# A change to a kernel

A Trainium2 kernel in raw Bass. Each change is traced through the code before it is run; then its result is given, and at the end why.

## The inputs

From the reference program:

~~~python
D_MODEL = 1024
BATCH = 1
SEQ = 256
DEPTH = 4
N_MIXERS = 3
N_GDN = (DEPTH + 2) // 3
N_SB = (DEPTH + 1) // 3
N_DSA = DEPTH // 3
D_FF = 2816
NORM_EPS = 1e-6
ROPE_THETA = 500000.0
Q_BLOCK = 128
GDN_HEADS = 8
GDN_HEAD_DIM = 128
GDN_DIM = GDN_HEADS * GDN_HEAD_DIM
GDN_CONV = 4
GDN_CHUNK = 64
GDN_IN = 4 * GDN_DIM + 2 * GDN_HEADS
SB_HEADS = 8
SB_HEAD_DIM = 128
SB_DIM = SB_HEADS * SB_HEAD_DIM
DSA_HEADS = 8
DSA_Q_RANK = 384
DSA_KV_RANK = 256
DSA_ROPE_DIM = 32
DSA_NOPE_DIM = 96
DSA_QK_DIM = DSA_ROPE_DIM + DSA_NOPE_DIM
DSA_V_DIM = 128
DSA_IDX_HEADS = 8
DSA_IDX_DIM = 64
DSA_TOPK_MAX = 256
DSA_IN = DSA_Q_RANK + DSA_KV_RANK + DSA_ROPE_DIM + DSA_IDX_DIM + DSA_IDX_HEADS
DEPTH_2 = 2
GLA_HEADS = 4
GLA_DK = 128
GLA_DV = 128
GLA_QK = GLA_HEADS * GLA_DK
GLA_V = GLA_HEADS * GLA_DV
GLA_GATE_RANK = 16
GLA_GATE_NORM = 16.0
GLA_CHUNK = 64
GMLP_GROUPS = 4
GMLP_GROUP_CH = 128
GMLP_WIDTH = GMLP_GROUPS * GMLP_GROUP_CH
GMLP_CHUNK = 128
MOBA_HEADS = 4
MOBA_HD = 128
def setup_inputs(seed=0):
    out = dict(first_inputs(seed))
    for name, value in second_inputs(seed + 1).items():
        if name != "x":
            out[name + "_2"] = value
    return out
def setup_inputs(seed=0):
    import zlib
    import numpy as np
    out = dict(_drawn_inputs(seed))
    spreads = {}
    factors = {'dsa_cq_norm': 3.186,
     'dsa_ckv_norm': 8.0,
     'dsa_kidx_norm': 3.281,
     'b_gate_2': 7.629,
     'gla_norm_w_2': 26.928,
     'gmlp_ln_g_2': 52.31,
     'gmlp_ln_b_2': 50.008,
     'gmlp_b_s_2': 2.996}
    for name, (base, spread) in spreads.items():
        noise = np.random.default_rng([zlib.crc32(name.encode()), seed]).standard_normal(out[name].shape)
        drawn = base * np.exp(spread * noise) if base else spread * noise
        out[name] = jnp.asarray(drawn.astype(out[name].dtype))
    for name, factor in factors.items():
        out[name] = (out[name] * factor).astype(out[name].dtype)
    return out
~~~

## The kernel

This version passes the check below. Parts that the changes do not touch are left out, as marked.

~~~python
from contextlib import ExitStack
import numpy as np
import concourse.bass as bass
from concourse import mybir
ALU = mybir.AluOpType
ACT = mybir.ActivationFunctionType
F32 = mybir.dt.float32
F32R = mybir.dt.float32r
I32 = mybir.dt.int32
AX = mybir.AxisListType.X
P = 128
D = 1024
S = 256
FF = 2816
NEG = -1.0e30
GONE = -3.0e38
RING = 5
AHEAD = 3
PIECE = 2048
SETX = "natural_log_exp_and_others"
C_ID, C_ONE, C_UT, C_SU, C_LS, C_BD, C_BDU, C_G64, C_LI, C_NEG = range(10)
N_MAT = 10
C_ROPE = N_MAT * P
C_INV = C_ROPE + 2 * 48
C_RST = C_INV + 16
C_EPS = C_RST + 256
N_CONST = C_EPS + 2
V_F1, V_MX, V_F2 = 0, 32, 64
V_CONV = 96
V_GDN = V_CONV + 2 * 4 * 24
V_CQ = V_GDN + 2
V_CKV = V_CQ + 3
V_GLA = V_CKV + 2
V_BG = V_GLA + 2
V_BS = V_BG + 8
V_LN = V_BS + 8
V_FN = V_LN + 64
N_VEC = V_FN + 8
R_AL, R_DT, R_KI = 0, 16, 32
N_ROW = 96
# ... lines 41 to 53 left out
        for half, r, at in ((16, 32, 0), (8, 16, 32)):
# ... lines 55 to 67 left out
class Queue:
    def __init__(self, name, sem):
        self.name, self.sem, self.ops, self.n, self.seen = name, sem, [], 0, {}
    def wait(self, *tokens):
        need = {}
        def add(t):
            if isinstance(t, list):
                for u in t:
                    add(u)
            elif t is not None and t[1]:
                need[t[0]] = max(need.get(t[0], 0), t[1])
        add(list(tokens))
        for k, v in need.items():
            if self.seen.get(k, 0) < v:
                self.seen[k] = v
                self.ops.append((None, k, v))
    def __call__(self, fn, *tokens, inc=True):
        self.wait(*tokens)
        if inc:
            self.n += 1
            self.ops.append((fn, self.sem, 1))
            return (self.sem, self.n)
        self.ops.append((fn, None, 0))
        return None
    def last(self):
        return (self.sem, self.n)
    def replay(self, eng):
        for fn, s, v in self.ops:
            if fn is None:
                eng.wait_ge(s, v)
            else:
                ins = fn(eng)
                if s is not None:
                    ins.then_inc(s, v)
class LateTokens(tuple):
    def __new__(cls, held):
        me = super().__new__(cls)
        me.held = held
        return me
    def __getitem__(self, k):
        return self.held[k]
class Prog:
    def __init__(self, nc, ctx, ten):
        self.nc, self.ten = nc, ten
        sem = lambda n: ctx.enter_context(nc.semaphore(n))
# ... lines 113 to 116 left out
        self.psb = [ctx.enter_context(nc.psum_tensor(f"ps{i}", [P, 512], F32)) for i in range(8)]
        self.made = {}
        at = self.base
# ... lines 120 to 141 left out
    def restart(self):
# ... lines 143 to 154 left out
        self.jobs = []
        self.lanes = 1
        self.xt = {}
        self.lt = [None] * 8
        self.rt = None
    def tensor(self, name, shape, dt, at):
        key = (name, at)
        if key not in self.made:
            h = self.nc.alloc_sbuf_tensor_at(f"{name}_{len(self.made)}", shape, dt, offset=at)
            self.made[key] = h[tuple(slice(None) for _ in shape)]
        return self.made[key]
    def alloc(self, name, shape, dt=F32):
        at = self.top
        n = 4
        for k in shape[1:]:
            n *= k
        self.top = at + (n + 31) // 32 * 32
        assert self.top <= self.end, (name, self.top - self.end)
        return self.tensor(name, shape, dt, at)
    def C(self, n, h=None):
        m = self.const[:, n * P:(n + 1) * P]
        if h is None:
            return m
        return m.unsqueeze(1).to_broadcast([P, h, P])
    def fence(self):
        qs = [self.pe, self.act, self.dve, self.pool]
        last = [q.last() for q in qs]
        for q in qs:
            q.wait(*[t for t, o in zip(last, qs) if o is not q and t[1]])
        return [t for t in last if t[1]]
    def soft(self):
        a, d, p = self.act.last(), self.dve.last(), self.pe.last()
        self.act.wait(d, p)
        self.dve.wait(a, p)
    def now(self):
        return [self.pe.last(), self.act.last(), self.dve.last(), self.pool.last()]
    def late_lt(self):
        return LateTokens(self.lt)
    def poll(self, n=1):
        for _ in range(n):
            for job in self.jobs[:self.lanes]:
                try:
                    next(job)
                except StopIteration:
                    self.jobs.remove(job)
    def drain(self):
        while self.jobs:
            self.poll()
    def load(self, dst, src, *tokens):
        i = self.nsmall % len(self.small)
        self.nsmall += 1
        if self.small_n[i]:
            self.sp.wait((self.small[i], self.small_n[i]))
        self.sp.wait(*tokens)
        self.small_n[i] += 16
        s = self.small[i]
        self.sp.ops.append((lambda e: e.dma_start(dst, src), s, 16))
        return (s, self.small_n[i])
    def _load_piece(self, p):
        i = p % RING
        dims, parts = self.pieces[p]
        view = self.view(self.raw[i], dims)
        if p >= RING:
            self.sp.wait(self.done_tok[p - RING])
        for idx, src in parts:
            dst = view[idx] if idx is not None else view
            self.sp.ops.append((lambda e, dst=dst, src=src: e.dma_start(dst, src), self.ring_sems[i], 16))
        n = self.ring_count.get(i, 0) + 16 * len(parts)
        self.ring_count[i] = n
        self.land[p] = (self.ring_sems[i], n)
    @staticmethod
    def view(t, dims):
        n = 1
        for d in dims:
            n *= d
        v = t[:, 0:n]
        if len(dims) == 2:
            v = v.rearrange("p (a b) -> p a b", a=dims[0])
        elif len(dims) == 3:
            v = v.rearrange("p (a b c) -> p a b c", a=dims[0], b=dims[1])
        return v
    def _split_piece(self, p):
        i = p % RING
        n = 1
        for d in self.pieces[p][0]:
            n *= d
        prev = self.done_tok[p - RING] if p >= RING else None
        r, h, l = self.raw[i][:, 0:n], self.hi[i][:, 0:n], self.lo[i][:, 0:n]
        a = self.act(lambda e: e.activation(h, r, ACT.Copy), self.land[p], prev)
        b = self.dve(lambda e: e.tensor_tensor(l, r, h.bitcast(F32), ALU.subtract), self.land[p], a)
        self.split_tok.append([a, b])
    def use(self, dims, parts):
# ... lines 247 to 252 left out
        if p == 0:
            self.ring_count, self.land = {}, {}
        while self.nload < min(len(self.pieces), p + RING) and (self.nload < RING or self.nload - RING < len(self.done_tok)):
            self._load_piece(self.nload)
            self.nload += 1
# ... lines 258 to 261 left out
    def done(self, tok):
        self.done_tok.append(tok)
        if self.pieces is not None and self.nload < len(self.pieces) and self.nload - RING < len(self.done_tok):
            self._load_piece(self.nload)
            self.nload += 1
    def bank(self):
        while self.bank_at % 8 in self.held:
            self.bank_at += 1
        assert len(self.held) < 8
        i = self.bank_at % 8
        self.bank_at += 1
        self.held.add(i)
        return i, self.psb[i], self.bank_free[i]
    def free(self, i, *tok):
        self.bank_free[i] = list(tok)
        self.held.discard(i)
    def projA(self, lhs, ltok, W, c0, n, evac, kts=None, src=None):
        pe = self.pe
        h_, l_ = lhs
        KT = kts
# ... lines 282 to 287 left out
        while k < KT:
            m = min(per, KT - k)
            if src is None:
                v = W[k * P:(k + m) * P, c0:c0 + n].rearrange("(a p) n -> p a n", p=P)
                dims, parts = (m, n), [(None, v)]
            else:
                dims, parts = src(k, m)
            wh, wl, wt = self.use(dims, parts)
            for j in range(m):
                for t in range(2):
                    for s in range(half):
                        b, ps, fr = banks[t][s]
                        o = ps[:, 0:w]
                        xs = slice(t * P, (t + 1) * P)
                        if src is None:
                            r1, r2 = wh[:, j, s * w:(s + 1) * w], wl[:, j, s * w:(s + 1) * w]
                        else:
# ... lines 305 to 311 left out
                        last[t][s] = pe(lambda e, o=o, a=c, r=r1, z=final: e.matmul(o, a, r, start=False, stop=z),
                                        inc=(final or (j == m - 1 and t == 1 and s == half - 1)))
                if (j % 2 or half == 2) and j < m - 1:
                    self.poll()
            self.done(pe.last())
# ... lines 317 to 322 left out
    def projB(self, lhs, ltok, W, c0, nt, evac, KT=8):
# ... lines 324 to 327 left out
        while i < nt:
# ... lines 329 to 334 left out
            for k0 in range(0, KT, 4):
                for q in range(m):
                    o = ps[:, q * S:(q + 1) * S]
                    for k in range(k0, min(KT, k0 + 4)):
# ... lines 339 to 341 left out
                        f, z = k == 0 and q == 0, k == KT - 1
                        pe(lambda e, o=o, a=a1, r=x1, f=f: e.matmul(o, a, r, start=f, stop=False, skip_group_check=True), inc=False)
                        pe(lambda e, o=o, a=a1, r=x2: e.matmul(o, a, r, start=False, stop=False, skip_group_check=True), inc=False)
                        tk = pe(lambda e, o=o, a=a2, r=x1, z=z: e.matmul(o, a, r, start=False, stop=z, skip_group_check=True), inc=z)
                if k0 + 4 >= KT:
                    self.done(pe.last())
# ... lines 348 to 353 left out
    def ac(self, out, in_, func, *tok, scale=1.0, bias=0.0, acc=None):
        return self.act(lambda e: e.activation(out, in_, func, scale=scale, bias=bias, accum_out=acc) if acc is not None
                        else e.activation(out, in_, func, scale=scale, bias=bias), *tok)
    def tt(self, out, a, b, op, *tok, q=None):
        return (q or self.dve)(lambda e: e.tensor_tensor(out, a, b, op), *tok)
    def ts(self, out, a, s1, s2, o0, o1, *tok, q=None):
        if o1 is None:
            return (q or self.dve)(lambda e: e.tensor_scalar(out, a, s1, None, o0), *tok)
        return (q or self.dve)(lambda e: e.tensor_scalar(out, a, s1, s2, o0, o1), *tok)
    def stt(self, out, a, s, b, o0, o1, *tok):
        return self.dve(lambda e: e.scalar_tensor_tensor(out, a, s, b, o0, o1), *tok)
    def cp(self, out, in_, *tok, q=None):
        if q is self.act:
            return self.ac(out, in_, ACT.Copy, *tok)
        return (q or self.dve)(lambda e: e.tensor_copy(out, in_), *tok)
    def mm(self, out, a, b, *tok, start=True, stop=True, inc=True):
        return self.pe(lambda e: e.matmul(out, a, b, start=start, stop=stop), *tok, inc=inc)
    def tr(self, out, a, *tok, inc=True):
        i = self.C(C_ID)
        return self.pe(lambda e: e.transpose(out, a, i), *tok, inc=inc)
    def xT(self, s, src, tok, g, bias=None):
        for k in (4 * s, 4 * s + 2):
            b, ps, fr = self.bank()
            self.pe.wait(fr, tok)
            for j in range(2):
                for t in range(2):
                    tk = self.tr(ps[:, j * S + t * P:j * S + (t + 1) * P], src[:, t, (k + j) * P:(k + j + 1) * P],
                                 inc=(j == 1 and t == 1))
            if bias is None:
# ... lines 383 to 387 left out
            else:
                for j in range(2):
                    y = self.junk[:, j * S:(j + 1) * S]
                    z = self.ts(y, ps[:, j * S:(j + 1) * S], g(k + j), bias(k + j), ALU.mult, ALU.add, tk, self.lt[(k + j + 6) % 8] if k + j >= 2 else None)
                    a = self.ac(self.xh[:, k + j, :], y, ACT.Copy, z)
                    z2 = self.tt(self.xl[:, k + j, :], y, self.xh[:, k + j, :].bitcast(F32), ALU.subtract, a)
                    self.lt[k + j] = [a, z2]
            self.free(b, z)
    def stats(self, s):
        for t in range(2):
            self.sq = self.ac(self.junk[:, :], self.x[:, t, 512 * s:512 * s + 512], ACT.Square, self.xt[t, s],
                              self.act.last(), acc=self.st[:, 2 * s + t:2 * s + t + 1])
    def stats_end(self):
        st = self.st
        z = self.tt(st[:, 4:6], st[:, 0:2], st[:, 2:4], ALU.add, self.sq)
        self.act(lambda e: e.preload_act_table_set(SETX), inc=False)
        a = self.ac(st[:, 6:8], st[:, 4:6], ACT.Ln, z, scale=1.0 / D, bias=self.const[:, C_EPS:C_EPS + 1])
        self.rt = self.ac(st[:, 16:18], st[:, 6:8], ACT.Exp, a, self.dve.last(), scale=-0.5)
    def normed(self, s, gcol):
        self.xT(s, self.x, [self.xt[0, s], self.xt[1, s]], lambda k: self.vec[:, gcol + k:gcol + k + 1])
        self.stats(s)
        if s == 1:
            self.stats_end()
        yield
    def rows_r(self):
        d = self.junk[:, 0:256]
        z = None
        for t in range(2):
            z = self.ts(d[:, t * P:(t + 1) * P], self.C(C_ID), self.st[:, 16 + t:17 + t], None, ALU.mult, None, self.rt, self.sq)
        b, ps, fr = self.bank()
        tk = self.mm(ps[:, 0:256], self.C(C_ONE), d, fr, z)
        a = self.cp(self.rbc[:, :], ps[:, 0:256], tk, self.dve.last(), q=self.act)
        self.free(b, a)
        return a
# ... lines 422 to 424 left out
            def evac(t, _, ps, tk, b, s=s):
                xs = x[:, t, s * 512:(s + 1) * 512]
                if keep is None:
                    z = self.stt(xs, ps, half, xs, ALU.mult, ALU.add, tk, self.xt.get((t, s)))
                else:
                    z = self.stt(xs, xs, keep, ps, ALU.mult, ALU.add, tk, self.xt.get((t, s)))
                self.free(b, z)
                self.xt[t, s] = z
                if nxt == "ln":
                    o = self.st[:, 64 + 12 * t + 6 * s:70 + 12 * t + 6 * s]
                    self.bn = self.dve(lambda e: e.bn_stats(o, xs), z)
# ... lines 436 to 475 left out
        def rest():
            self.xT(1, x, [self.xt[0, 1], self.xt[1, 1]], gf, bf)
            self.rows(1, rt, b)
            yield
        self.jobs.append(rest())
    def rows(self, s, rt, b):
        for t in range(2):
            xs = self.x[:, t, 512 * s:512 * s + 512]
            q = self.pool if t else self.dve
            z = self.tt(xs, xs, self.lrow[:, 0, 512 * s:512 * s + 512], ALU.mult, self.xt[t, s], self.pe.last(), rt, q=q)
            if b is not None:
                z = self.tt(xs, xs, self.lrow[:, 1, 512 * s:512 * s + 512], ALU.add, z, q=q)
            self.xt[t, s] = z
    def rstd(self, xs, n, epsi, out, junk, *tok):
        m = len(xs)
        ss = self.st[:, 0:m]
        for t, xt in enumerate(xs):
            a = self.ac(junk, xt, ACT.Square, *tok, self.act.last(), acc=self.st[:, t:t + 1])
        a = self.ac(self.st[:, 8:8 + m], ss, ACT.Ln, a, scale=1.0 / n, bias=self.const[:, C_EPS + epsi:C_EPS + epsi + 1])
        return self.ac(out, self.st[:, 8:8 + m], ACT.Exp, a, scale=-0.5)
# ... lines 496 to 520 left out
    def ffn(self, wgu, wdn, nxt):
# ... lines 522 to 549 left out
        for c in range(11):
            def src(k, m, c=c):
                v = wgu[k * P:(k + m) * P, :].rearrange("(a p) (u f) -> p a u f", p=P, u=2)
                return (m, 2, 256), [((slice(None), slice(None), u), v[:, :, u, c * 256:(c + 1) * 256]) for u in range(2)]
            toks, slots = [], []
            def evac(t, s, ps, tk, b):
                i = n[0] % 4
                n[0] += 1
                a = self.ac(sg[i][:, :], ps[:, 0:256], ACT.Silu, tk, self.rt, scale=r[:, t:t + 1])
                z = self.stt(hb[i][:, :], ps[:, 256:512], r[:, t:t + 1], sg[i][:, :], ALU.mult, ALU.mult, a, tk, rd[i])
                self.free(b, z)
                toks.append(z)
                slots.append(i)
            self.projA((self.xh, self.xl), self.late_lt(), wgu, 0, 512, evac, kts=8, src=src)
            pend.append((c, toks, slots))
            flush(1)
        def rest():
            flush(0)
            yield
        self.jobs.append(rest())
        self.tail((hh, hl), LateTokens(hts), wdn, 22, 0.5, nxt)
    def gdn(self, i, w_in, w_out, nxt):
# ... lines 572 to 594 left out
        X = (self.xh, self.xl)
        bat = []
        def evba(a0, m, ps, tk, b):
            a = self.cp(baT[:, :], ps, tk, fe, q=self.act)
            self.free(b, a)
            bat.append(a)
# ... lines 601 to 655 left out
        def silu(t0):
            v = qkv[:, t0:t0 + 8, :]
            a = self.ac(v, v, ACT.Silu, ct[t0 // 2:t0 // 2 + 4])
            for k in range(8):
                qt[t0 + k] = a
# ... lines 661 to 668 left out
        def slot():
            return free.pop(0)
        def give(s, *t):
            free.append((s, [u for u in t if u is not None]))
        qn = [None] * 16
        at = {"keD": [None, None], "kraw": [None, None], "qd": [None, None]}
        def norms():
            def mean(hp):
                v = qkv[:, 2 * hp:2 * hp + 2, :].rearrange("p a b -> p (a b)")
                s1, f1 = slot()
                sq = s1[:, :, :].rearrange("p a b -> p (a b)")
                a = self.ac(sq, v, ACT.Square, f1, qt[2 * hp])
                return v, s1, sq, a
            def root(v, s1, sq, a):
                b, ps, fr = self.bank()
                tk = self.mm(ps[:, :], C(C_ONE), sq, a, fr)
                a = self.ac(sq, ps[:, :], ACT.Ln, tk, bias=self.const[:, C_EPS:C_EPS + 1])
                self.free(b, a)
                return self.ac(sq, sq, ACT.Exp, a, scale=-0.5)
# ... lines 688 to 741 left out
        TT = qkv[:, 16:24, :].rearrange("p a (c d) -> p (a c) d", c=2)
        Ls = [None] * 4
        def prepare(g):
# ... lines 745 to 759 left out
            for h in range(4):
                gcol = GC[:, t, h0 + h:h0 + h + 1]
                z2 = self.ts(d2[:, h, :], ps[:, h * P:(h + 1) * P], gcol, 0.0, ALU.subtract, ALU.min, tk, f2)
            e2 = self.ac(d2[:, :, :], d2[:, :, :], ACT.Exp, z2)
            if t == 0:
                for h in range(4):
                    z2 = self.tt(KE[:, 0, h0 + h:h0 + h + 1], ps[:, h * P + 127:h * P + 128], GC[:, 0, h0 + h:h0 + h + 1], ALU.subtract, tk)
                self.free(b, z2)
                at["keD"][g] = self.ac(KE[:, 1, h0:h0 + 4], KE[:, 0, h0:h0 + 4], ACT.Exp, z2)
            else:
                er, f3 = slot()
                ert = self.ac(er[:, :, :], ps[:, :].rearrange("p (a b) -> p a b", a=4), ACT.Exp, tk, f3, z2)
                self.free(b, ert, z2)
            yield
            while qn[8 + h0 + 3] is None:
# ... lines 775 to 804 left out
        def mm4(lh, rh, *tok):
            b, ps, fr = self.bank()
            for h in range(4):
                tk = self.mm(ps[:, h * P:(h + 1) * P], lh[:, h, :], rh[:, h, :], fr, *tok, inc=(h == 3))
            return b, ps[:, :].rearrange("p (a b) -> p a b", a=4), tk
        def tr4(a_, *tok):
            b, ps, fr = self.bank()
            for h in range(4):
                tk = self.tr(ps[:, h * P:(h + 1) * P], a_[:, h, :], fr, *tok, inc=(h == 3))
            return b, ps[:, :].rearrange("p (a b) -> p a b", a=4), tk
        def keepit(bpt, eng):
            b, ps, tk = bpt
            s, f = slot()
            z = self.cp(s[:, :, :], ps, tk, f, q=eng)
            self.free(b, z)
            return s, z
        def addto(bpt, base, bt_, op=ALU.add):
            b, ps, tk = bpt
            s, f = slot()
            if op is ALU.add:
                z = self.tt(s[:, :, :], ps, base, ALU.add, tk, bt_, f)
            else:
                z = self.stt(s[:, :, :], ps, -1.0, base, ALU.mult, ALU.add, tk, bt_, f)
            self.free(b, z)
            return s, z
# ... lines 830 to 904 left out
        def chain(g):
            yield from prepare(g)
            yield from inverse(g)
# ... lines 908 to 910 left out
        def apply(g):
            while ttk[g] is None or at["kraw"][g] is None:
                yield
            h0 = 4 * g
# ... lines 915 to 982 left out
        self.projB(X, lt, w_in, 2048, 8, ev(16))
        self.lanes = 3
        zt = []
        def evz(s0):
            def f(t, s, ps, tk, b):
                a = self.ac(zs[:, t, s0 * 512:(s0 + 1) * 512], ps, ACT.Copy, tk, rin, self.rt, scale=r[:, t:t + 1])
                self.free(b, a)
                zt.append(a)
            return f
# ... lines 992 to 998 left out
        for j in range(8):
            free.append((self.tensor(f"sx{j}", [P, 4, P], F32, self.at_xT + 2048 * j), [done]))
        self.lanes = 5
        self.drain()
        self.lanes = 1
        self.tail((oh, ol), LateTokens(hts), w_out, 8, 1.0, nxt)
    def sba(self, w_in, w_out, nxt):
        C = self.C
        self.soft()
        NB = 7
# ... lines 1009 to 1019 left out
        def ev(first):
            def f(a0, m, ps, tk, b):
                if not rb:
                    rb.append(self.rows_r())
                a0 += first
                i = ps.rearrange("p (a b) -> p a b", a=m)
                a = self.stt(qk[:, a0:a0 + m, :], i, float(P) ** -0.5 if a0 < 8 else 1.0,
                             self.rbc[:, :].unsqueeze(1).to_broadcast([P, m, S]), ALU.mult, ALU.mult, tk, fe, rb[0])
                self.free(b, a)
                qt[a0 // 2] = a
            return f
# ... lines 1031 to 1035 left out
        def scores(h):
            z_, e_, l_, m_ = bufs[h % NB]
            b, ps, fr = self.bank()
            self.pe.wait(fr, qt[h // 2], qt[4 + h // 2])
            self.mm(ps[:, 0:256], qk[:, 8 + h, 0:P], qk[:, h, :], inc=False)
            tk = self.mm(ps[:, 256:384], qk[:, 8 + h, P:256], qk[:, h, P:256])
            zt[h] = self.cp(z_, ps[:, 0:384], tk, e_free[h % NB], q=self.act)
            self.free(b, zt[h])
            d = self.stt(e_, z_, -1.0, z_, ALU.mult, ALU.max, zt[h], e_free[h % NB])
            a = self.ac(e_, e_, ACT.Exp, d, scale=-1.0)
            et[h] = self.ac(l_, e_, ACT.Ln, a, bias=1.0)
        def plus(h):
            z_, e_, l_, m_ = bufs[h % NB]
            d = self.stt(m_, z_, 0.0, l_, ALU.max, ALU.add, et[h])
            self.tt(m_[:, 0:P], m_[:, 0:P], C(C_SU), ALU.mult, d)
            mt[h] = self.tt(m_[:, 256:384], m_[:, 256:384], C(C_SU), ALU.mult, d)
        def sums(h):
            z_, e_, l_, m_ = bufs[h % NB]
            b, ps, fr = self.bank()
            self.pe.wait(fr, mt[h])
            self.mm(ps[:, 0:256], self.C(C_LI), m_[:, 0:256], stop=False, inc=False)
            self.mm(ps[:, P:256], self.C(C_ONE), m_[:, 256:384], start=False, inc=False)
            tk = self.mm(ps[:, 256:384], self.C(C_LI), m_[:, 256:384])
            d = self.tt(e_, z_, ps[:, 0:384], ALU.subtract, tk)
            self.free(b, d)
            d = self.ts(e_, e_, 0.0, None, ALU.min, None, d)
            a = self.ac(e_, e_, ACT.Exp, d)
            vt_[h] = a
        def future(h):
            z_, e_, l_, m_ = bufs[h % NB]
            self.tt(e_[:, 0:P], e_[:, 0:P], C(C_SU), ALU.mult, vt_[h])
            vt_[h] = self.tt(e_[:, 256:384], e_[:, 256:384], C(C_SU), ALU.mult, vt_[h])
        def values(h):
            z_, e_, l_, m_ = bufs[h % NB]
            d = vt_[h]
            b, ps, fr = self.bank()
            self.pe.wait(fr, d, vt[h // 4])
            self.mm(ps[:, 0:256], v[:, 0, h * P:(h + 1) * P], e_[:, 0:256], stop=False, inc=False)
            tk = self.mm(ps[:, P:256], v[:, 1, h * P:(h + 1) * P], e_[:, 256:384], start=False)
            a = self.ac(oh[:, h, :], ps[:, 0:256], ACT.Copy, tk)
            z = self.tt(ol[:, h, :], ps[:, 0:256], oh[:, h, :].bitcast(F32), ALU.subtract, a, tk)
            self.free(b, z)
            ht.extend([a, z])
            e_free[h % NB] = [tk]
        def heads():
            for n in range(9):
                while n < 8 and (qt[n // 2] is None or n - held[1] >= NB):
                    yield
                    if held[1] < n - 1 and len(vt[held[1] // 4]) == 2:
# ... lines 1085 to 1104 left out
        X = (self.xh, self.xl)
# ... lines 1106 to 1109 left out
            def evv(t, s, ps, tk, b, s0=s0):
                z = self.ac(v[:, t, s0 * 512:(s0 + 1) * 512], ps, ACT.Copy, tk, fe, self.rt, scale=r[:, t:t + 1])
                self.free(b, z)
                vt[s0].append(z)
            self.projA(X, lt, w_in, 2048 + 512 * s0, 512, evv, kts=8)
        self.drain()
        self.tail((oh, ol), ht, w_out, 8, 1.0, nxt)
    def attention(self, qT, kT, v, mask, heads, scale, oh, ol, o0, toks, ht):
        sb = [self.alloc(f"ats{j}", [P, 384])[:, :] for j in range(4)]
        pb = [self.alloc(f"atp{j}", [P, 384])[:, :] for j in range(2)]
# ... lines 1120 to 1122 left out
        def scores(h):
            s_ = sb[h % 4]
            b, ps, fr = self.bank()
            self.pe.wait(fr, toks)
            self.mm(ps[:, 0:P], qT[:, h, 0:P], kT[:, h, 0:P], inc=False)
            tk = self.mm(ps[:, P:384], qT[:, h, P:256], kT[:, h, :])
            c = sm[:, 8 * h:8 * h + 8]
            z1 = self.stt(s_[:, 0:P], ps[:, 0:P], scale, mask(0), ALU.mult, ALU.add, tk, s_free[h % 4])
            z2 = self.stt(s_[:, P:384], ps[:, P:384], scale, mask(1), ALU.mult, ALU.add, tk)
            self.free(b, z2)
            self.dve(lambda e: e.tensor_reduce(c[:, 0:1], s_[:, 0:P], AX, ALU.max, negate=True), z1)
            z = self.dve(lambda e: e.tensor_reduce(c[:, 1:2], s_[:, P:384], AX, ALU.max, negate=True), z2)
            self.ac(s_[:, 0:P], s_[:, 0:P], ACT.Exp, z, bias=c[:, 0:1], acc=c[:, 2:3])
            et[h] = self.ac(s_[:, P:384], s_[:, P:384], ACT.Exp, z, bias=c[:, 1:2], acc=c[:, 3:4])
        def scale_rows(h):
            s_, c = sb[h % 4], sm[:, 8 * h:8 * h + 8]
            z = self.dve(lambda e: e.reciprocal(c[:, 4:6], c[:, 2:4]), et[h])
            self.ts(s_[:, 0:P], s_[:, 0:P], c[:, 4:5], None, ALU.mult, None, z)
            nt[h] = self.ts(s_[:, P:384], s_[:, P:384], c[:, 5:6], None, ALU.mult, None, z)
        def turn(h):
            s_ = sb[h % 4]
            b, ps, fr = self.bank()
            self.pe.wait(fr, nt[h])
            self.tr(ps[:, 0:P], s_[:, 0:P], inc=False)
            self.tr(ps[:, P:256], s_[:, P:256], inc=False)
            tk = self.tr(ps[:, 256:384], s_[:, 256:384])
            s_free[h % 4] = tk
            pt[h] = self.cp(pb[h % 2], ps[:, 0:384], tk, p_free[h % 2], q=self.act)
            self.free(b, pt[h])
        def values(h):
            p_ = pb[h % 2]
            b, ps, fr = self.bank()
            self.pe.wait(fr, pt[h])
            self.mm(ps[:, 0:256], v[:, 0, h * P:(h + 1) * P], p_[:, 0:256], stop=False, inc=False)
            tk = self.mm(ps[:, P:256], v[:, 1, h * P:(h + 1) * P], p_[:, 256:384], start=False)
            a = self.ac(oh[:, o0 + h, :], ps[:, 0:256], ACT.Copy, tk)
            z = self.tt(ol[:, o0 + h, :], ps[:, 0:256], oh[:, o0 + h, :].bitcast(F32), ALU.subtract, a, tk)
            self.free(b, z)
            ht.extend([a, z])
            p_free[h % 2] = tk
        for n in range(heads + 4):
            if 3 <= n < heads + 3:
                turn(n - 3)
            if n >= 4:
                values(n - 4)
            if n < heads:
                scores(n)
            if 1 <= n < heads + 1:
                scale_rows(n - 1)
            yield
    def rope(self, v, cos, sin, half, tmp, *tok):
        n = v.shape[1]
        cb = cos.unsqueeze(1).to_broadcast([P, n, half])
        sb = sin.unsqueeze(1).to_broadcast([P, n, half])
        x1, x2 = v[:, :, 0:half], v[:, :, half:2 * half]
        t = [tmp[:, j] for j in range(4)]
        self.tt(t[0], x1, cb, ALU.mult, *tok, self.dve.last())
        self.tt(t[1], x2, sb, ALU.mult, *tok)
        self.tt(t[2], x2, cb, ALU.mult, *tok)
        z = self.tt(t[3], x1, sb, ALU.mult, *tok)
        self.tt(x1, t[0], t[1], ALU.subtract, z)
        return self.tt(x2, t[2], t[3], ALU.add, z)
    def headsT(self, src, n, dst, tok, scale=None):
        out = []
        for h in range(0, n, 2):
            b, ps, fr = self.bank()
            self.pe.wait(fr, tok)
            for j in range(2):
                for t in range(2):
                    tk = self.tr(ps[:, j * S + t * P:j * S + (t + 1) * P], src[:, t, (h + j) * P:(h + j + 1) * P],
                                 inc=(j == 1 and t == 1))
            q = self.act if h % 4 else None
            z = self.cp(dst[:, h:h + 2, :], ps[:, :].rearrange("p (a b) -> p a b", a=2), tk, q=q)
            self.free(b, z)
            out.append(z)
        return out
    def dsa(self, W, w_uq, w_qidx, w_uk, w_uv, w_out, nxt):
        C, st, cst = self.C, self.st, self.const
        self.soft()
        self.top = self.scr
        A1 = self.alloc("dqT", [P, 8, S])
        A2 = self.alloc("dkT", [P, 8, S])
        A3 = self.alloc("dv", [P, 2, D])
        A4 = self.alloc("dq", [P, 2, D])
        msk = self.alloc("dmsk", [P, 384])
        late = self.top
        pj = self.alloc("dpj", [P, 2, 744])
        cqh = self.alloc("cqh", [P, 5, S], F32R)
        cql = self.alloc("cql", [P, 5, S], F32R)
        qi = self.alloc("dqi", [P, 2, 512])
        qiT = self.alloc("dqiT", [P, 4, S])
        rt_ = self.alloc("drt", [P, 4, 8, 16])
        sc = self.alloc("dsc", [P, 384])
        rl = [self.alloc(f"drl{j}", [P, 384]) for j in range(2)]
        wk = self.alloc("dwk", [P, 384])
        lt = self.late_lt()
        fe = self.now()
        r = st[:, 16:18]
        pt = {0: [], 1: []}
        at = {}
        def evp(n, c0, w):
            def f(t, s, ps, tk, b):
                o = pj[:, t, c0:c0 + w]
                z = self.ac(o, ps, ACT.Copy, tk, fe, self.rt, scale=r[:, t:t + 1])
                self.free(b, z)
                pt[n].append(z)
            return f
        junk = A1[:, 0:2, :].rearrange("p a b -> p (a b)")
        ropes = [cst[:, C_ROPE + 48 * t:C_ROPE + 48 * (t + 1)] for t in range(2)]
        kix = A2[:, 0:2, :].rearrange("p a (b c) -> p a b c", b=2)
        kix2 = A2[:, 2:4, :]
        def square(n, c0, w, tok):
            for t in range(2):
                a = self.ac(junk[:, 0:w], pj[:, t, c0:c0 + w], ACT.Square, tok, self.act.last(), acc=st[:, 20 + 2 * n + t:21 + 2 * n + t])
            return self.ac(st[:, 28 + 2 * n:30 + 2 * n], st[:, 20 + 2 * n:22 + 2 * n], ACT.Ln, a, scale=1.0 / w, bias=cst[:, C_EPS:C_EPS + 1])
        def normq():
            a = square(0, 0, 384, pt[0])
            a = self.ac(st[:, 36:38], st[:, 28:30], ACT.Exp, a, scale=-0.5)
            yield
            for t in range(2):
                v = pj[:, t, 0:384]
                z = self.ts(v, v, st[:, 36 + t:37 + t], None, ALU.mult, None, a)
            yield
            at["cq"] = self.toT([pj[:, t, 0:384] for t in range(2)], z, cqh, cql, 3, g=lambda k: self.vec[:, V_CQ + k:V_CQ + k + 1])
            yield
        def normk():
            a = square(1, 384, 256, pt[1])
            a = square(2, 672, 64, pt[1])
            a = self.ac(st[:, 38:42], st[:, 30:34], ACT.Exp, a, scale=-0.5)
            yield
            for t in range(2):
                v = pj[:, t, 384:640]
                zc = self.ts(v, v, st[:, 38 + t:39 + t], None, ALU.mult, None, a)
                v = pj[:, t, 672:736]
                z = self.stt(v, v, st[:, 40 + t:41 + t], self.row[:, R_KI:R_KI + 64], ALU.mult, ALU.mult, a)
            yield
            at["ck"] = self.toT([pj[:, t, 384:640] for t in range(2)], zc, cqh, cql, 2, g=lambda k: self.vec[:, V_CKV + k:V_CKV + k + 1], k0=3)
            z0 = self.dve(lambda e: e.memset(kix, 0.0), fe)
            yield
            for t in range(2):
                q = ropes[t]
                z = self.rope(pj[:, t, 640:672].unsqueeze(1), q[:, 0:16], q[:, 16:32], 16, rt_[:, :, 0:1, :], z)
                z = self.rope(pj[:, t, 672:736].unsqueeze(1), q[:, 32:40], q[:, 40:48], 8, rt_[:, :, 0:1, 0:8], z)
                self.cp(kix[:, t, 0, 0:64], pj[:, t, 672:736], z, z0)
                z = self.cp(kix[:, t, 1, 64:128], pj[:, t, 672:736], z, z0)
            at["k"] = z
            yield
            self.ts(pj[:, 0, 736:744], pj[:, 0, 736:744], float(8 ** -0.5 * 64 ** -0.5), None, ALU.mult, None, pt[1])
            at["w"] = self.ts(pj[:, 1, 736:744], pj[:, 1, 736:744], float(8 ** -0.5 * 64 ** -0.5), None, ALU.mult, None, pt[1])
            b, ps, fr = self.bank()
            for eo in range(2):
                for t in range(2):
                    tk = self.tr(ps[:, eo * S + t * P:eo * S + (t + 1) * P], kix[:, t, eo, :], fr, z, inc=(eo == 1 and t == 1))
            at["kT"] = self.cp(kix2, ps[:, :].rearrange("p (a b) -> p a b", a=2), tk, fe)
            self.free(b, at["kT"])
            yield
        X = (self.xh, self.xl)
        self.projA(X, lt, W, 0, 384, evp(0, 0, 384), kts=8)
        self.jobs.append(normq())
        self.projA(X, lt, W, 384, 360, evp(1, 384, 360), kts=8)
        self.drain()
        self.jobs.append(normk())
        qtk, qik = [], []
        def evi(t, s, ps, tk, b):
            z = self.cp(qi[:, t, :], ps, tk, fe, q=self.act)
            self.free(b, z)
            qik.append(z)
        self.projA((cqh, cql), at["cq"], w_qidx, 0, 512, evi, kts=3)
        def turn_index():
            for t in range(2):
                q = ropes[t]
                z = self.rope(qi[:, t, :].rearrange("p (h d) -> p h d", h=8), q[:, 32:40], q[:, 40:48], 8, rt_[:, :, :, 0:8], qik)
            yield
            at["qiT"] = self.headsT(qi, 4, qiT, z)
            yield
        self.jobs.append(turn_index())
        def evq(t, s, ps, tk, b):
            z = self.cp(A4[:, t, s * 512:(s + 1) * 512], ps, tk, fe, q=self.act)
            self.free(b, z)
            qtk.append(z)
        self.projA((cqh, cql), at["cq"], w_uq, 0, 1024, evq, kts=3)
        self.drain()
        def turn_q():
            for t in range(2):
                q = ropes[t]
                z2 = self.rope(A4[:, t, :].rearrange("p (h d) -> p h d", h=8), q[:, 0:16], q[:, 16:32], 16, rt_[:, :, :, :], qtk)
                yield
            yield
            at["qT"] = self.headsT(A4, 8, A1, z2)
            yield
        def index():
            rr = [None, None]
            acc = None
            for h in range(8):
                b, ps, fr = self.bank()
                self.pe.wait(fr, at["qiT"], at["kT"])
                self.mm(ps[:, 0:P], qiT[:, h // 2, 0:P], kix2[:, h % 2, 0:P], inc=False)
                tk = self.mm(ps[:, P:384], qiT[:, h // 2, P:256], kix2[:, h % 2, :])
                j = h % 2
                a = self.ac(rl[j][:, :], ps[:, 0:384], ACT.Relu, tk, rr[j], fe)
                self.free(b, a)
                for t, sl in ((0, slice(0, P)), (1, slice(P, 384))):
                    w = pj[:, t, 736 + h:737 + h]
                    if h == 0:
                        z = self.ts(sc[:, sl], rl[j][:, sl], w, None, ALU.mult, None, a, at["w"], fe)
                    else:
                        z = self.stt(sc[:, sl], rl[j][:, sl], w, sc[:, sl], ALU.mult, ALU.add, a, at["w"], acc)
                acc = z
                rr[j] = z
                if h % 2:
                    yield
            z = self.tt(sc[:, 0:P], sc[:, 0:P], C(C_NEG), ALU.add, acc)
            z = self.tt(sc[:, 256:384], sc[:, 256:384], C(C_NEG), ALU.add, acc, z)
            m8 = st[:, 48:64]
            both = ((0, slice(0, P)), (1, slice(P, 384)))
            z = [z, z]
            for rnd in range(8):
                src = sc if rnd == 0 else wk
                for t, sl in both:
                    mm_ = m8[:, 8 * t:8 * t + 8]
                    z[t] = self.dve(lambda e, mm_=mm_, s=src[:, sl]: e.max(mm_, s), z[t])
                for t, sl in both:
                    mm_ = m8[:, 8 * t:8 * t + 8]
                    z[t] = self.dve(lambda e, mm_=mm_, s=src[:, sl], o=wk[:, sl]: e.match_replace(o, mm_, s, GONE), z[t])
                if rnd % 2:
                    yield
            for t, sl in both:
                z[t] = self.ts(wk[:, sl], wk[:, sl], GONE, NEG, ALU.not_equal, ALU.mult, z[t])
                z[t] = self.ts(sc[:, sl], sc[:, sl], NEG * 0.5, NEG, ALU.is_lt, ALU.mult, z[t])
                z[t] = self.tt(msk[:, sl], sc[:, sl], wk[:, sl], ALU.min, z[t], fe)
            yield
        self.jobs += [index(), turn_q()]
        self.poll(2)
        kA = A4[:, :, :].rearrange("p t (h d) -> p t h d", h=8)
        ke, ve = [], []
        cX = (cqh[:, 3:5, :], cql[:, 3:5, :])
        def evv(t, s, ps, tk, b):
            z = self.cp(A3[:, t, s * 512:(s + 1) * 512], ps, tk, fe, q=self.act)
            self.free(b, z)
            ve.append(z)
        self.lanes = 2
        self.projA(cX, at["ck"], w_uv, 0, 1024, evv, kts=2)
        while "qT" not in at:
            self.poll()
        def evk(t, s, ps, tk, b):
            z = self.cp(kA[:, t, 4 * s:4 * s + 4, 32:128], ps.rearrange("p (h d) -> p h d", h=4), tk, self.pe.last(), q=self.act)
            self.free(b, z)
            ke.append(z)
        self.projA(cX, at["ck"], w_uk, 0, 768, evk, kts=2)
        for t in range(2):
            z = self.cp(kA[:, t, :, 0:32], pj[:, t, 640:672].unsqueeze(1).to_broadcast([P, 8, 32]), ke, self.pe.last(), q=self.act)
            ke.append(z)
        self.drain()
        self.lanes = 1
        kTt = self.headsT(A4, 8, A2, ke)
        self.soft()
        self.top = late
        oh = self.alloc("doh", [P, 8, S], F32R)
        ol = self.alloc("dol", [P, 8, S], F32R)
        ht = []
        for _ in self.attention(A1, A2, A3, lambda t: msk[:, 0:P] if t == 0 else msk[:, P:384], 8, float(P) ** -0.5,
                                oh, ol, 0, [*at["qT"], *kTt, *ve], ht):
            pass
        self.tail((oh, ol), ht, w_out, 8, 1.0, nxt)
    def mixer2(self, l, W, wg, lng, lnb, ws, wb, wo, pos):
        C, st, cst, vec = self.C, self.st, self.const, self.vec
        self.soft()
        fe = self.now()
        self.top = self.scr
        brh = self.alloc("brh", [P, 12, S], F32R)
        brl = self.alloc("brl", [P, 12, S], F32R)
        top = self.top
        lt = self.late_lt()
        X = (self.xh, self.xl)
        gq = self.alloc("gq", [P, 4, S])
        gk = self.alloc("gk", [P, 4, S])
        gv = self.alloc("gv", [P, 2, 2, 512])
        gg = self.alloc("gg", [P, 2, 512])
        oo = self.alloc("goo", [P, 2, 512])
        gT = self.alloc("gT", [P, S])
        wgt = self.alloc("wgt", [16, 512])
        top2 = self.top
        gu = self.alloc("mu", [P, 2, 512])
        gz = self.alloc("mz", [P, 2, 512])
        rows = self.alloc("mrow", [P, 2, 512])
        wS = self.alloc("mws", [P, 4, P])
        wT = self.alloc("mwt", [P, 4, P])
        top3 = self.top
        qq = self.alloc("oq", [P, 2, 512])
        kk = self.alloc("ok", [P, 2, 512])
        vv = self.alloc("ov", [P, 2, 512])
        tmp = self.alloc("otmp", [P, 4, 4, 16])
        cs = self.alloc("ocs", [P, 2, 2, 16])
        wi = self.alloc("owi", [P, 2, 4, 16])
        pi = self.alloc("opi", [P, 2], I32)
        mask1 = self.alloc("omask", [P, 256])
        over = self.top
        self.top = top - 2 * 12 * 1024 + 4096
        tb = self.alloc("gtb", [P, 4, S])
        t1 = self.alloc("gt1", [P, 4, S])
        self.top = top - 12 * 1024 + 4096
        t2 = self.alloc("gt2", [P, 4, S])
        kd = self.alloc("gkd", [P, 2, 512])
        self.top = over
        wtok = self.load(wgt[:, :], wg, fe)
        ptk = self.load(pi[:, :], pos, fe)
        r1 = self.load(rows[:, 0, :], lng.partition_broadcast(P), fe)
# ... lines 1430 to 1435 left out
        def angles():
            z = self.cp(pf, pi[:, :], ptk)
            for t in range(2):
                w0, w1 = wi[:, t, 0, :], wi[:, t, 3, :]
                z = a0 = self.ts(w0, cst[:, C_INV:C_INV + 16], pf[:, t:t + 1], None, ALU.mult, None, z)
                for n, off in ((1, 0.0), (0, 0.5)):
                    w2 = wi[:, t, 1 + n, :]
                    z = self.ts(w1, w0, float(np.float32(1 / (2 * np.pi))), 0.5 * off, ALU.mult, ALU.add, a0, z)
                    z = self.ts(w1, w1, 12582912.0, -12582912.0, ALU.add, ALU.add, z)
                    src = w0
                    for part in TWO_PI:
                        z = self.stt(w2, w1, -part, src, ALU.mult, ALU.add, z)
                        src = w2
                    if off:
                        z = self.ts(w2, w2, float(np.float32(np.pi / 2)), None, ALU.add, None, z)
# ... lines 1451 to 1454 left out
        qk_t = []
        def evf(dst):
            def f(a0, m, ps, tk, b):
                a = self.cp(dst[:, a0:a0 + m, :], ps.rearrange("p (a b) -> p a b", a=m), tk, fe, q=self.act)
                self.free(b, a)
                qk_t.append(a)
            return f
        lr = []
        def evl(a0, m, ps, tk, b):
            a = self.cp(gT[:, :], ps, tk, fe)
            self.free(b, a)
            lr.append(a)
# ... lines 1467 to 1471 left out
        at = {}
# ... lines 1473 to 1508 left out
        def evv(t, s, ps, tk, b):
            for c in range(2):
                z = self.ts(gv[:, c, t, :], ps, msk[c], None, ALU.mult, None, tk, fe)
            self.free(b, z)
            vt.append(z)
        self.projA(X, lt, W, 1024, 512, evv, kts=8)
        def evg(t, s, ps, tk, b):
            a = self.ac(gg[:, t, :], ps, ACT.Copy, tk, fe)
            self.free(b, a)
            gt.append(a)
# ... lines 1519 to 1522 left out
        def gla():
# ... lines 1524 to 1536 left out
            z1 = self.dve(lambda e: e.memset(t1[:, :, :], 0.0), tk)
            z2 = self.dve(lambda e: e.memset(t2[:, :, :], 0.0), zk)
            for c in range(4):
                d = t1 if c % 2 == 0 else t2
                zq2 = self.cp(v4(d)[:, :, c, :], v4(gq)[:, :, c, :], z1, z2, zq)
            yield
            att = tb
# ... lines 1544 to 1601 left out
        mt = []
        for c, dst in ((0, gu), (1, gz)):
            def evm(t, s, ps, tk, b, dst=dst):
                a = self.ac(dst[:, t, :], ps, ACT.Copy, tk, fe)
                self.free(b, a)
                mt.append(a)
# ... lines 1608 to 1659 left out
        self.jobs.append(gmlp())
        self.lanes = 2
        tks = []
        for c, dst in ((0, qq), (1, kk), (2, vv)):
            def evo(t, s, ps, tk, b, dst=dst):
                a = self.cp(dst[:, t, :], ps, tk, fe, q=self.act)
                self.free(b, a)
                tks.append(a)
            self.projA(X, lt, W, 3088 + 512 * c, 512, evo, kts=8)
        self.drain()
        self.lanes = 1
        def moba():
            z = []
# ... lines 1673 to 1679 left out
            self.top = top
            qT = self.alloc("oqT", [P, 4, S])
            kT = self.alloc("okT", [P, 4, S])
            at_ = self.headsT(qq, 4, qT, z)
            yield
            at_ += self.headsT(kk, 4, kT, z)
            yield
            a = self.attention(qT, kT, vv, lambda t: C(C_NEG) if t == 0 else mask1[:, :], 4, float(P) ** -0.5,
                               brh, brl, 8, [*at_, *tks, mk], bl[2])
            for _ in a:
# ... lines 1690 to 1702 left out
        def turned(s0):
            t = self.toT([y[:, 0, 512 * s0:512 * s0 + 512], y[:, 1, 512 * s0:512 * s0 + 512]], [yt[0, s0], yt[1, s0]],
                         brh, brl, 4, k0=4 * s0)
            hts[4 * s0:4 * s0 + 4] = [t] * 4
            yield
# ... lines 1708 to 1710 left out
                def evs(t, s, ps, tk, b):
                    j = n[0] % 4
                    n[0] += 1
                    a = self.ac(sg[j][:, :], ps, ACT.Exp, tk, sr[j], fe, scale=-1.0)
                    self.free(b, a)
                    a = self.ac(sg[j][:, :], sg[j][:, :], ACT.Ln, a, bias=1.0)
                    a = self.ac(sg[j][:, :], sg[j][:, :], ACT.Exp, a, scale=-1.0)
                    sgt[t] = (j, a)
# ... lines 1719 to 1721 left out
                def evy(t, s, ps, tk, b):
                    j, z = sgt[t]
                    ys = y[:, t, 512 * s0:512 * s0 + 512]
                    if br == 0:
                        z = self.tt(ys, ps, sg[j][:, :], ALU.mult, tk, z, fe)
                        self.free(b, z)
                    else:
                        z = self.tt(sg[j][:, :], ps, sg[j][:, :], ALU.mult, tk, z)
                        self.free(b, z)
                        z = self.tt(ys, ys, sg[j][:, :], ALU.add, z, yt[t, s0])
                    sr[j] = z
                    yt[t, s0] = z
# ... lines 1734 to 1738 left out
    def ffn2(self, w1, w2):
# ... lines 1740 to 1743 left out
        NH = 2
# ... lines 1745 to 1771 left out
            def evac(t, s, ps, tk, b):
                if t == 0:
                    flush(0)
                i = n[0] % NH
                n[0] += 1
                a = self.ac(hb[i][:, :], ps, ACT.Relu, tk, rd[i])
                self.free(b, a)
                a = self.ac(hb[i][:, :], hb[i][:, :], ACT.Square, a)
                toks.append(a)
                slots.append(i)
            self.projA((self.xh, self.xl), lt, w1, 512 * c, 512, evac, kts=8)
            pend.append((c, toks, slots))
        def rest():
            flush(0)
            yield
        self.jobs.append(rest())
        self.tail((hh, hl), LateTokens(hts), w2, 32, 1.0, "ln", keep=ALPHA)
ALPHA = float(4 ** 0.25)
TWO_PI = (6.28125, 0.0019350051879882812, 3.019916050561733e-07)
PI_LOW = 3.1415925
def program(nc, t, out, stages=None):
    ctx = ExitStack()
    with ctx:
        p = Prog(nc, ctx, t)
        for turn in range(2):
# ... lines 1797 to 1801 left out
            for q in (p.pe, p.act, p.dve, p.pool):
                q.wait(c0, c1, c2, c3)
            todo = list(stages or STAGES)
            for t_ in range(2):
                for h_ in range(2):
                    p.xt[t_, h_] = None
            p.sq = None
            def gains(st):
                if st is None:
                    return None
                n, *a = st
                return {"ffn1": V_F1, "ffn2": V_F2}[n] + 8 * a[0] if n in ("ffn1", "ffn2") else \
                    V_MX + 8 * {"gdn": 3 * (a or [0])[0], "sb": 1, "dsa": 2}[n] if n in ("gdn", "sb", "dsa") else "rms"
            if isinstance(gains(todo[0]), int):
                for s_ in range(2):
# ... lines 1817 to 1854 left out
        def _(e):
            p.sp.replay(e)
        @block.tensor
        def _(e):
            p.pe.replay(e)
        @block.vector
        def _(e):
            p.dve.replay(e)
        @block.scalar
        def _(e):
            p.act.replay(e)
        @block.gpsimd
        def _(e):
            p.pool.replay(e)
STAGES = []
# ... lines 1870 to 1873 left out
    def cols(a):
        a = np.asarray(a)
        return np.ascontiguousarray(a.reshape(-1, P).T)
# ... lines 1877 to 1887 left out
WEIGHTS = ["ffn1_w_gu", "ffn1_w_down", "ffn2_w_gu", "ffn2_w_down", "gdn_w_in", "gdn_w_out", "sb_w_in", "sb_w_out",
# ... lines 1889 to 1891 left out
def kernel(**inputs):
    import concourse.bacc as _bacc
    from concourse.bass_utils import run_bass_kernel_spmd as _run
    nc = _bacc.Bacc("TRN2", target_bir_lowering=False, num_devices=1)
    arrays = {f"in_{k}": np.ascontiguousarray(v) for k, v in lay_out(inputs).items()}
    t = {k[3:]: nc.dram_tensor(k, a.shape, mybir.dt.from_np(a.dtype), kind="ExternalInput").ap() for k, a in arrays.items()}
    out = nc.dram_tensor("out_0", (1, S, D), F32, kind="ExternalOutput").ap()
    program(nc, t, out)
    r = _run(nc, [arrays], core_ids=[0])
    return r.results[0]["out_0"]
~~~

## The check

Each version is built for the chip and then run in the instruction-level simulator with its race detector on. The run must end, and the outputs must be finite and agree with the reference within bounds. A version can fail by a data race, a semaphore race, a deadlock, NaN or inf, wrong values, a read of memory that it has not written, or a refusal by the build. The simulator fills memory that was never written with NaN and refuses most reads of bytes that still belong to an earlier tile. The race detector takes semaphore waits and drains, with what follows from them, as order. Queue order serves between TensorE's matmuls and transposes, except in the row-tile case below; on another engine it does not order a compute instruction's write after an earlier compute instruction's read, whatever the distance. It also counts as data races, when nothing orders them, two engines on one PSUM bank and 32-partition quadrant, reads included; two matmuls from different row tiles of one tiling mode into one bank and quadrant; and two Pool instructions in which different Q7 cores both read or both write the same 16 partitions, the cores being counted from each operand's start partition. A wait on an engine's compute instruction covers its earlier compute instructions. Most reads of SBUF or PSUM bytes last written under another tensor's name are refused, padding included.

## Change 1, to the kernel above

~~~diff
--- before.py
+++ after.py
@@ -1182,7 +1182,7 @@
         z = self.tt(t[3], x1, sb, ALU.mult, *tok)
         self.tt(x1, t[0], t[1], ALU.subtract, z)
         return self.tt(x2, t[2], t[3], ALU.add, z)
-    def headsT(self, src, n, dst, tok, scale=None):
+    def headsT(self, src, n, dst, tok, act=False):
         out = []
         for h in range(0, n, 2):
             b, ps, fr = self.bank()
@@ -1191,7 +1191,7 @@
                 for t in range(2):
                     tk = self.tr(ps[:, j * S + t * P:j * S + (t + 1) * P], src[:, t, (h + j) * P:(h + j + 1) * P],
                                  inc=(j == 1 and t == 1))
-            q = self.act if h % 4 else None
+            q = self.act if act or h % 4 else None
             z = self.cp(dst[:, h:h + 2, :], ps[:, :].rearrange("p (a b) -> p a b", a=2), tk, q=q)
             self.free(b, z)
             out.append(z)
@@ -1293,9 +1293,10 @@
                 q = ropes[t]
                 z = self.rope(qi[:, t, :].rearrange("p (h d) -> p h d", h=8), q[:, 32:40], q[:, 40:48], 8, rt_[:, :, :, 0:8], qik)
             yield
-            at["qiT"] = self.headsT(qi, 4, qiT, z)
+            at["qiT"] = self.headsT(qi, 4, qiT, z, act=True)
             yield
         self.jobs.append(turn_index())
+        self.lanes = 2
         def evq(t, s, ps, tk, b):
             z = self.cp(A4[:, t, s * 512:(s + 1) * 512], ps, tk, fe, q=self.act)
             self.free(b, z)
@@ -1308,7 +1309,7 @@
                 z2 = self.rope(A4[:, t, :].rearrange("p (h d) -> p h d", h=8), q[:, 0:16], q[:, 16:32], 16, rt_[:, :, :, :], qtk)
                 yield
             yield
-            at["qT"] = self.headsT(A4, 8, A1, z2)
+            at["qT"] = self.headsT(A4, 8, A1, z2, act=True)
             yield
         def index():
             rr = [None, None]
@@ -1350,6 +1351,7 @@
                 z[t] = self.ts(wk[:, sl], wk[:, sl], GONE, NEG, ALU.not_equal, ALU.mult, z[t])
                 z[t] = self.ts(sc[:, sl], sc[:, sl], NEG * 0.5, NEG, ALU.is_lt, ALU.mult, z[t])
                 z[t] = self.tt(msk[:, sl], sc[:, sl], wk[:, sl], ALU.min, z[t], fe)
+            at["mask"] = z
             yield
         self.jobs += [index(), turn_q()]
         self.poll(2)
@@ -1374,8 +1376,9 @@
             ke.append(z)
         self.drain()
         self.lanes = 1
-        kTt = self.headsT(A4, 8, A2, ke)
+        kTt = self.headsT(A4, 8, A2, ke, act=True)
         self.soft()
+        self.dve.wait(at["mask"])
         self.top = late
         oh = self.alloc("doh", [P, 8, S], F32R)
         ol = self.alloc("dol", [P, 8, S], F32R)
~~~

### Trace

1. The diff, in order.
   - `headsT`: the unused `scale` parameter becomes `act=False`. The copy's engine becomes `self.act if act or h % 4 else None`. This touches one PSUM bank per pair of heads and the destination.
   - `turn_index`: `headsT(qi, 4, qiT, z, act=True)`.
   - `self.lanes = 2` is set before the `w_uq` projection.
   - `turn_q`: `headsT(A4, 8, A1, z2, act=True)`.
   - `index`: `at["mask"] = z` after the mask loop.
   - After the projections: `headsT(A4, 8, A2, ke, act=True)` and, after `self.soft()`, `self.dve.wait(at["mask"])`.

2. Callers of `headsT`. The printed ones pass four positional arguments, or four plus `act`; none passes `scale`. With n=8, h is 0, 2, 4, 6. The old engines were DVE, ACT, DVE, ACT; the new ones are all ACT. With n=4, h=0 moves to ACT. The copy becomes `activation(..., ACT.Copy)` from PSUM fp32 to SBUF fp32, a legal pair for ScalarE. The shapes of `dst[:, h:h+2, :]` and the rearranged bank stay equal.

3. PSUM banks. Does the moved copy share a bank with another engine? PE waits `fr` before its four transposes, ACT waits `tk` (inc on the last), and `self.free(b, z)` stores the ACT token for the next owner. Each bank is acquired and freed inside one generator step. For `w_uq`, projA holds up to four banks, and each job then takes one at a time, so `len(self.held) < 8` holds. Closed.

4. `qiT[:, 0:2]` now gets its first write from ACT. Older users of that scratch: `evp` already made ACT wait `fe`, which is PE, ACT, DVE and Pool at entry. The copy also waits `tk`, whose transposes waited the rope's `z`, which waited `qik`. `index` makes PE wait `at["qiT"]`, now two ACT tokens. Ordered.

5. `A1[:, 0:2]` was `junk` for `square`, written by ACT. Is the new ACT write ordered after those writes? The last square feeds Ln, then Exp `a`, which the DVE `ts` in `normk` waits. Later `turn_q`'s first rope multiply waits `self.dve.last()`, PE waits `z2`, and the copy waits `tk`. The chain passes through semaphores all the way, so queue order is not relied on.

6. `A2` holds `kix` (0:2) and `kix2` (2:4). `kix` is written by DVE and read by transposes that waited `z`. `kix2` is written by DVE (`at["kT"]`) and read by `index` matmuls. `headsT(A4, 8, A2, ke)` comes after `drain()`, so its transposes follow those matmuls on PE. ACT's `tk` wait covers the earlier PE instructions and the DVE writes that PE waited for. All four ACT copies are ordered.

7. `lanes = 2` during `w_uq`. The jobs are `[normk, turn_index]`, so each poll steps both.
   - First trip: normk does squares and Exp; turn_index does both ropes on `qi`, using `rt_[:, :, :, 0:8]`.
   - Second trip: turn_index does `headsT` into `qiT`.
   - A later trip than the first: normk ropes `pj` through `rt_[:, :, 0:1, :]`.

   Does `rt_` race between the jobs? `rope` issues six operations with no yield inside, and its first waits `self.dve.last()`. Every earlier DVE read and write of `rt_` is therefore complete before `t[0]`, and t[1] to t[3] sit behind the same wait. The last two operations read `t` after `z`. No overlap.

8. Do values carried across yields survive the interleaving? `z`, `z0` and `zc` are locals of `normk`. `at["k"]`, `at["w"]`, `at["kT"]`, `at["ck"]` and `at["qiT"]` are distinct keys. The body of toT is left out; it is called inside a single step and turn_index touches only `qi`, `qiT`, `rt_`. `qik` is filled by `evi` in a projection issued before the append. The `drain()` after `w_uq` finishes both jobs before any key is read.

9. `self.lanes` stays 2 at `self.jobs += [index(), turn_q()]; self.poll(2)`. Previously both polls stepped only `index`; now `turn_q` runs its two ropes as well.
   - A4 is complete: the ropes wait `qtk`, filled by `evq`.
   - `index` at h=0..3 uses `sc`, `rl`, `pj` columns 736 and up, `qiT` and `kix2`. The rope changes A4 and `rt_`. These are disjoint.
   - The middle trips put headsT into A1 while `w_uv` writes A3, also disjoint.

   `evk` overwrites A4 only after `while "qT" not in at`, and waits `self.pe.last()`, which covers the A4 transposes.

10. Does any wait run in a circle? Every token handed to a queue comes from an instruction already recorded. ACT waits PE, PE waits DVE, and DVE waits ACT instructions issued earlier. Piece loading still follows `done_tok` in projection order, which the jobs do not alter, since `headsT` takes no piece. The use, projA and toT lines left out are unchanged.

11. The mask. In `attention`, DVE's `stt` reads `mask(0)` = `msk[:, 0:P]`, last written by DVE. The Trainium skill on the Vector engine states that a same-engine read after write is unsafe without a semaphore. The old order came through DVE copies in `kTt`: PE waited them and DVE waited PE. With all copies on ACT that path is gone. Is it replaced? `z` is a two-entry list of the final `tt` tokens for t=0 and t=1, assigned outside the loop. `Queue.wait` unfolds lists and keeps the larger count. `self.dve.wait(at["mask"])` puts a wait on DVE's own semaphore before any attention instruction. `index` has ended by `drain()`, so the key exists. Closed by that line.

12. Scratch reuse after `self.top = late`, from offset 0:
    - old: pj 0–5952, cqh to 11072, cql to 16192, qi to 20288, qiT to 24384, rt_ to 26432;
    - new: doh 0–8192, dol to 16384, ats0–3 to 22528, atp0–1 to 25600.

    DVE's first `s_` write lands over `qi` and `qiT`, and `ol` lands over `cqh`/`cql`. Against ACT and PE, `self.soft()` waits both. Against DVE's own earlier accesses, is everything before the mask token? `turn_q` yields four times and its ropes are in its first two steps. `index` yields about nine times, so the ropes precede the mask operations. `evv`, `evk` and the rope-column copies are ACT, and no DVE instruction of this block follows the mask. The wait on the mask therefore covers all DVE reads of `pj`, `qi`, `rt_`, `sc` and `wk`. ACT's writes to `atp` wait DVE's last through `soft`.

13. Attention's inputs. PE waits `[*at["qT"], *kTt, *ve]`, now ACT tokens only, and these are the real writers of A1, A2 and A3. `values` reads A3 on PE behind `ve`. Nothing read there comes from an unwaited writer.

14. Weighing. No array is new and no arithmetic changed. The riskiest new access is DVE's read of `msk` once the DVE copies in `kTt` are gone; `self.dve.wait(at["mask"])` closes it. Next is `rt_` shared by two interleaved jobs, closed by `self.dve.last()` in `rope`. The forecast is a pass, with the remaining doubt in the unprinted lines.

Verdict before the run: it passes the check (chance of passing: 90 in 100).

### Result

The version passed the check.

## Why change 1 passed

A near version failed with a data race:

~~~text
RaceCondition: Single-core race (core 0)
READ(dmsk_110_159) without proper synchronization with prior op WRITE(dmsk_110_159) which is DVE instruction #951, but this READ is only synchronized with DVE instructions through #950.
Prior Instruction I-19507 : DVE TensorTensor wait:S[s_dve]>=950 out=[dt.float32@dmsk_110_159_set+128:[[384, 128], [1, 256]]] in=[dt.float32@dsc_117_166_set+128:[[384, 128], [1, 256]], dt.float32@dwk_120_169_set+128:[[384, 128], [1, 256]]] op=AluOpType.min  update:S[s_dve]++1
[cut]
~~~

From that version to this one:

~~~diff
--- before.py
+++ after.py
@@ -1352,4 +1352,5 @@
                 z[t] = self.ts(sc[:, sl], sc[:, sl], NEG * 0.5, NEG, ALU.is_lt, ALU.mult, z[t])
                 z[t] = self.tt(msk[:, sl], sc[:, sl], wk[:, sl], ALU.min, z[t], fe)
+            at["mask"] = z
             yield
         self.jobs += [index(), turn_q()]
@@ -1378,4 +1379,5 @@
         kTt = self.headsT(A4, 8, A2, ke, act=True)
         self.soft()
+        self.dve.wait(at["mask"])
         self.top = late
         oh = self.alloc("doh", [P, 8, S], F32R)
~~~

The easiest break is DVE's read of `msk[:, P:384]` in `attention`. DVE wrote it, and the Vector engine page of the Trainium skill says a same-engine read after write needs a semaphore. In the kernel before the change, half of the copies in `kTt` ran on DVE after the mask. PE waited for those tokens, and DVE's `stt` waited for PE's `tk`, so the mask write was ordered. `act=True` moves all of these copies to ACT. `soft()` makes DVE wait for ACT and PE only, never for itself.

The near version lacks `at["mask"] = z` and `self.dve.wait(at["mask"])`. Its message names the t=1 `tt` into `msk` as DVE #951, 256 columns from offset 128. The later read is synchronized only through #950. That matches the `wait:S[s_dve]>=950` carried by #951 itself: DVE had waited for the inputs of the last mask operation and for nothing later. The message cuts off the reader; it is likely the `stt` with `mask(1)`. The t=0 half falls under #950 by program order of its tokens.

With the two lines, `z` holds both final tokens, `Queue.wait` keeps the larger, and DVE waits for it before any attention instruction. Interleaving the jobs is safe because `rope` has no yield and first waits for `self.dve.last()`.

On a chip. No chip run of this version is shown, and a pass in the simulator leaves that open.

The trace in hindsight. The forecast was right, and step 11 decided it: it found the lost path through `kTt` and the line replacing it. Step 12 is false in "DVE's first `s_` write lands over `qi` and `qiT`": ats0 spans 16384 to 17920, inside `qi` (16192 to 20288) only. Its "no DVE instruction of this block follows the mask" is unproven: `_split_piece` puts DVE subtractions in every projection, and their place relative to the mask is not fixed by printed lines. Step 7's "First trip: normk does squares and Exp" is a guess, since `normk` was already queued during the `w_qidx` projection and could have been polled there. Steps 3, 7, 8 and 10 lean on left-out projA, toT or use lines. The pass settles the doubts on `rt_`, lanes and scratch reuse for the checker.

To carry over. When copies move from DVE to ACT, list every DVE result that DVE reads later and was ordered only through those copies' tokens. Check that a DVE wait (on its own semaphore, or on an instruction of another engine that had itself waited for that write) or a drain now covers the last write.
